# A change to a kernel

A Trainium2 kernel in Tile. Each change is traced through the code before it is run; then its result is given, and at the end why.

## The inputs

From the reference program:

~~~python
D_MODEL = 2048
BATCH = 1
SEQ = 512
DEPTH = 1
PLE_DIM = 256
ATTN_WIDTH = D_MODEL // 2
CONV_WIDTH = D_MODEL - ATTN_WIDTH
HEAD_DIM = 64
N_Q_HEADS = ATTN_WIDTH // HEAD_DIM
N_KV_HEADS = 4
GQA_GROUP = N_Q_HEADS // N_KV_HEADS
KV_WIDTH = N_KV_HEADS * HEAD_DIM
WINDOW = 128
BLOCK = 128
ROT_DIM = HEAD_DIM // 4
ROPE_THETA = 500000.0
CONV_K = 3
CONV_GROUPS = 16
EPS = 1e-6
NEG_INF = -1e30
SEG_WIDTHS = (ATTN_WIDTH, KV_WIDTH, KV_WIDTH, ATTN_WIDTH,
              CONV_WIDTH, CONV_WIDTH, CONV_WIDTH, CONV_WIDTH)
IN_WIDTH = sum(SEG_WIDTHS)
SPLITS = [int(v) for v in np.cumsum(SEG_WIDTHS)[:-1]]
kernel_name = "hymba_swa_sink_shortconv_ple"
_drawn_inputs = setup_inputs
def setup_inputs(seed: int = 0) -> dict:
    key = jax.random.key(seed)
    ks = jax.random.split(key, 16)
    f32 = jnp.float32
    nrm = lambda k, shape, scale: jax.random.normal(k, shape, f32) * scale
    return {
        "x": nrm(ks[0], (BATCH, SEQ, D_MODEL), 1.0),
        "p": nrm(ks[1], (DEPTH, BATCH, SEQ, PLE_DIM), 1.0),
        "norm_gain": 1.0 + nrm(ks[2], (DEPTH, D_MODEL), 0.02),
        "w_in": nrm(ks[3], (DEPTH, D_MODEL, IN_WIDTH), D_MODEL ** -0.5),
        "q_norm_gain": 1.0 + nrm(ks[4], (DEPTH, HEAD_DIM), 0.02),
        "k_norm_gain": 1.0 + nrm(ks[5], (DEPTH, HEAD_DIM), 0.02),
        "attn_sinks": nrm(ks[6], (DEPTH, N_Q_HEADS), 0.5),
        "conv_w": nrm(ks[7], (DEPTH, CONV_K, CONV_WIDTH), CONV_K ** -0.5),
        "w_out": nrm(ks[8], (DEPTH, D_MODEL, D_MODEL), D_MODEL ** -0.5),
        "ple_gate_norm_gain": 1.0 + nrm(ks[9], (DEPTH, D_MODEL), 0.02),
        "w_ple_gate": nrm(ks[10], (DEPTH, D_MODEL, D_MODEL), D_MODEL ** -0.5),
        "b_ple_gate": nrm(ks[11], (DEPTH, D_MODEL), 0.01),
        "w_ple_proj": nrm(ks[12], (DEPTH, PLE_DIM, D_MODEL), PLE_DIM ** -0.5),
        "ple_norm_gain": 1.0 + nrm(ks[13], (DEPTH, D_MODEL), 0.02),
    }
def setup_inputs(seed=0):
    import zlib
    import numpy as np
    out = dict(_drawn_inputs(seed))
    spreads = {}
    factors = {'norm_gain': 3.79,
     'q_norm_gain': 180.33,
     'k_norm_gain': 154.707,
     'attn_sinks': 200.0,
     'ple_gate_norm_gain': 200.0,
     'b_ple_gate': 200.0,
     'ple_norm_gain': 200.0}
    for name, (base, spread) in spreads.items():
        noise = np.random.default_rng([zlib.crc32(name.encode()), seed]).standard_normal(out[name].shape)
        drawn = base * np.exp(spread * noise) if base else spread * noise
        out[name] = __import__('jax').numpy.asarray(drawn.astype(out[name].dtype))
    for name, factor in factors.items():
        out[name] = (out[name] * factor).astype(out[name].dtype)
    return out
~~~

## The kernel

This version passes the check below.

~~~python
from contextlib import ExitStack
import numpy as np
import concourse.bass as bass
import concourse.tile as tile
from concourse import mybir
from concourse._compat import with_exitstack
F32 = mybir.dt.float32
F32R = mybir.dt.float32r
AF = mybir.ActivationFunctionType
ALU = mybir.AluOpType
P = 128
T = 512
D = 2048
KT = D // P
NB = T // P
HD = 64
NH = 16
NKV = 4
ROT = 16
EPS = 1e-6
NEG = -1e30
TQ, TK, TV, TGA, TCB, TCC, TCH, TGC = 0, 8, 10, 12, 20, 28, 36, 44
NIN = 52
def f32(ap):
    return ap.bitcast(F32)
@with_exitstack
def hymba_layer(ctx: ExitStack, tc: tile.TileContext, io):
    nc = tc.nc
    PSUM = bass.MemoryType.PSUM
    ctx.enter_context(tc.manual_schedule(engines={mybir.EngineType.PE}))
    const = ctx.enter_context(tc.tile_pool(name="const", bufs=1))
    big = ctx.enter_context(tc.tile_pool(name="big", bufs=65))
    wraw = ctx.enter_context(tc.tile_pool(name="wraw", bufs=3))
    wsp = ctx.enter_context(tc.tile_pool(name="wsp", bufs=2))
    ps_g = ctx.enter_context(tc.tile_pool(name="ps_g", bufs=2, space=PSUM))
    ps_s = ctx.enter_context(tc.tile_pool(name="ps_s", bufs=1, space=PSUM))
    ps_t = ctx.enter_context(tc.tile_pool(name="ps_t", bufs=2, space=PSUM))
    ps_o = ctx.enter_context(tc.tile_pool(name="ps_o", bufs=1, space=PSUM))
    ps_m = ctx.enter_context(tc.tile_pool(name="ps_m", bufs=1, space=PSUM))
    rowp = ctx.enter_context(tc.tile_pool(name="rowp", bufs=3))
    small = ctx.enter_context(tc.tile_pool(name="small", bufs=4))
    dram = ctx.enter_context(tc.tile_pool(name="dram", bufs=1, space=bass.MemoryType.DRAM))
    def cload(name, shape):
        t = const.tile(shape, F32, name=name)
        nc.gpsimd.dma_start(t, io[name])
        return t
    jobs = [io["w_ple_proj"][i] for i in range(4)]
    order = [TK, TK + 1, TV, TV + 1] + [TQ + i for i in range(8)]
    for i in range(8):
        order += [TCC + i, TCH + i, TCB + i]
    order += [TGA + i for i in range(8)] + [TGC + i for i in range(8)]
    jobs += [io["w_in"][t, hf] for t in order for hf in range(2)]
    jobs += [io["w_out"][t, hf] for t in range(KT) for hf in range(2)]
    jobs += [io["w_ple_gate"][t, hf] for t in range(KT) for hf in range(2)]
    raws, splits = {}, {}
    RAW_AHEAD, SPLIT_AHEAD = 2, 1
    def want(i):
        for j in range(min(i + RAW_AHEAD + 1, len(jobs))):
            if j not in raws:
                raws[j] = wraw.tile([P, 8, P], F32, name="raw")
                nc.sync.dma_start(raws[j], jobs[j])
        for j in range(min(i + SPLIT_AHEAD + 1, len(jobs))):
            if j not in splits:
                wh = wsp.tile([P, 8, P], F32R, name="wh")
                wl = wsp.tile([P, 8, P], F32R, name="wl")
                nc.scalar.copy(wh, raws[j])
                nc.vector.tensor_tensor(wl, raws[j], f32(wh), op=ALU.subtract)
                splits[j] = (wh, wl)
        return splits[i]
    def split_tile(src, scale=None, name="s"):
        h = big.tile([P, T], F32R, tag="big", name=name + "h")
        l = big.tile([P, T], F32R, tag="big", name=name + "l")
        if scale is None:
            nc.scalar.copy(h, src)
            nc.vector.tensor_tensor(l, src, f32(h), op=ALU.subtract)
        else:
            nc.scalar.activation(h, src, AF.Copy, scale=scale)
            nc.vector.scalar_tensor_tensor(l, src, scale, f32(h), op0=ALU.mult, op1=ALU.subtract)
        return h, l
    later = []
    clock = [0]
    def at(when, fn):
        later.append((when, len(later), fn))
    def tick():
        clock[0] += 1
        for item in sorted(x for x in later if x[0] <= clock[0]):
            later.remove(item)
            item[2]()
    def flush():
        while later:
            tick()
    def mm3(ps, wh, wl, ah, al, first, last):
        nc.tensor.matmul(ps, wh, ah, start=first, stop=False)
        nc.tensor.matmul(ps, wh, al, start=False, stop=False)
        nc.tensor.matmul(ps, wl, ah, start=False, stop=last)
    job = [4]
    def gemm_tile(acts):
        ps = ps_g.tile([P, T], F32, name="psg")
        for hf in range(2):
            wh, wl = want(job[0])
            job[0] += 1
            for kk in range(8):
                k = hf * 8 + kk
                mm3(ps, wh[:, kk, :], wl[:, kk, :], *acts[k], k == 0, k == KT - 1)
                if kk % 2:
                    tick()
        return ps
    start = ExitStack()
    stage = start.enter_context(tc.tile_pool(name="stage", bufs=2))
    pt = stage.tile([P, 2, T], F32, name="pt", bufs=1)
    nc.sync.dma_start(pt, io["p"])
    want(0)
    xt = []
    for k in range(KT):
        x_k = big.tile([P, T], F32, tag="big", name="x")
        (nc.scalar if k % 2 else nc.sync).dma_start(x_k, io["x"][k])
        xt.append(x_k)
    ident = cload("ident", [P, P])
    norm_g = cload("norm_gain", [P, KT])
    gate_g = cload("ple_gate_norm_gain", [P, KT])
    gate_b = cload("b_ple_gate", [P, KT])
    ple_g = cload("ple_norm_gain", [P, KT])
    ind = cload("ind", [P, 2])
    mask = cload("mask", [P, 2 * P])
    qg, kg = cload("q_norm_gain", [P, 2]), cload("k_norm_gain", [P, 2])
    sink = cload("attn_sinks", [P, NH])
    convw = cload("conv_w", [P, 3, 8])
    half_neg = const.tile([P, 16], F32, name="half_neg")
    nc.gpsimd.memset(half_neg, -0.5)
    ones2 = const.tile([P, 2], F32, name="ones2")
    nc.gpsimd.memset(ones2, 1.0)
    nsink = const.tile([P, NH], F32, name="nsink")
    nc.vector.tensor_scalar(nsink, sink, -1.0, None, op0=ALU.mult)
    def rstd(src, n, width, out):
        ms = small.tile([P, 16], F32, name="ms")
        nc.vector.tensor_scalar(ms[:, :width], src, 1.0 / n, EPS, op0=ALU.mult, op1=ALU.add)
        nc.gpsimd.tensor_tensor(out, ms[:, :width], half_neg[:, :width], op=ALU.pow)
    def rstd_rows(acc, n, name):
        pm = ps_m.tile([P, T], F32, name="psm")
        for b in range(NB):
            nc.tensor.matmul(pm[:, 2 * b : 2 * b + 2], acc[:, b * P : (b + 1) * P], ones2, start=True, stop=True)
        r = small.tile([P, NB], F32, name="r_" + name)
        rstd(pm[:, 0 : 2 * NB : 2], n, NB, r)
        rb = big.tile([P, NB, P], F32, tag="big", name="rb")
        nc.vector.tensor_copy(rb, r.unsqueeze(2).broadcast_to([P, NB, P]))
        pb = ps_m.tile([P, T], F32, name="psm")
        for b in range(NB):
            nc.tensor.transpose(pb[:, b * P : (b + 1) * P], rb[:, b, :], ident)
        out = rowp.tile([P, T], F32, tag="rows", name="rows_" + name)
        nc.scalar.copy(out, pb)
        return out
    pth = stage.tile([P, 2, T], F32R, name="pth", bufs=1)
    ptl = stage.tile([P, 2, T], F32R, name="ptl", bufs=1)
    nc.scalar.copy(pth, pt)
    nc.vector.tensor_tensor(ptl, pt, f32(pth), op=ALU.subtract)
    e_dram = dram.tile([KT, P, T], F32, name="e_dram")
    sumsq_e = rowp.tile([P, T], F32, tag="rows", name="sumsq_e")
    for i in range(KT):
        wh, wl = want(i // 4)
        ps = ps_g.tile([P, T], F32, name="psg")
        for k in range(2):
            b = (i % 4) * 2 + k
            mm3(ps, wh[:, b, :], wl[:, b, :], pth[:, k, :], ptl[:, k, :], k == 0, k == 1)
        e_i = stage.tile([P, T], F32, name="e_i")
        nc.scalar.copy(e_i, ps)
        nc.gpsimd.dma_start(e_dram[i], e_i)
        if i == 0:
            nc.gpsimd.tensor_tensor(sumsq_e, e_i, e_i, op=ALU.mult)
        else:
            sq = stage.tile([P, T], F32, name="sq_e")
            nc.gpsimd.tensor_tensor(sq, e_i, e_i, op=ALU.mult)
            nc.gpsimd.tensor_tensor(sumsq_e, sumsq_e, sq, op=ALU.add)
    acc = stage.tile([P, T], F32, name="acc_x", bufs=1)
    for k in range(KT):
        if k == 0:
            nc.scalar.activation(acc, xt[0], AF.Square)
        else:
            sq = stage.tile([P, T], F32, name="sq_x")
            nc.scalar.activation(sq, xt[k], AF.Square)
            nc.vector.tensor_tensor(acc, acc, sq, op=ALU.add)
    rx = rstd_rows(acc, D, "x")
    hs = []
    for k in range(KT):
        h_k = stage.tile([P, T], F32, name="h_k")
        nc.vector.scalar_tensor_tensor(h_k, xt[k], norm_g[:, k : k + 1], rx, op0=ALU.mult, op1=ALU.mult)
        hs.append(split_tile(h_k, name="hs"))
    re_rows = rstd_rows(sumsq_e, D, "e")
    start.close()
    mixraw = [None] * 16
    with ExitStack() as att:
        tab = att.enter_context(tc.tile_pool(name="tab", bufs=1))
        ap = att.enter_context(tc.tile_pool(name="ap", bufs=2))
        cw = att.enter_context(tc.tile_pool(name="cw", bufs=2))
        cos = tab.tile([P, T], F32, name="cos")
        sin = tab.tile([P, T], F32, name="sin")
        nc.gpsimd.dma_start(cos, io["cos"])
        nc.gpsimd.dma_start(sin, io["sin"])
        half = ROT // 2
        shuf = [i + half if i < half else i - half if i < ROT else i for i in range(32)]
        vv = tab.tile([P, NB, NKV, 2, HD], F32R, name="vv")
        nscale = tab.tile([P, NB, NH], F32, name="nscale")
        def head_sums(ps):
            sq = cw.tile([P, T], F32, tag="cw", name="sqh", bufs=4)
            nc.scalar.activation(sq, ps, AF.Square)
            pm = ps_m.tile([P, T], F32, name="psm")
            for b in range(NB):
                nc.tensor.matmul(pm[:, 2 * b : 2 * b + 2], sq[:, b * P : (b + 1) * P], ind, start=True, stop=True)
            return pm[:, : 2 * NB]
        def rotate(ps, g):
            t1 = cw.tile([P, T], F32, tag="cw", name="rot", bufs=4)
            sh = cw.tile([P, T], F32, tag="cw", name="shf", bufs=4)
            nc.vector.stream_shuffle(sh, ps, shuf)
            nc.vector.scalar_tensor_tensor(t1, ps, g[:, 0:1], cos, op0=ALU.mult, op1=ALU.mult)
            nc.vector.scalar_tensor_tensor(sh, sh, g[:, 1:2], sin, op0=ALU.mult, op1=ALU.mult)
            nc.vector.tensor_tensor(t1, t1, sh, op=ALU.add)
            return t1
        khh, kll = [None] * NKV, [None] * NKV
        for t in range(2):
            ps = gemm_tile(hs)
            sums = head_sums(ps)
            kr = rotate(ps, kg)
            r = small.tile([P, 2 * NB], F32, name="rk")
            rstd(sums, HD, 2 * NB, r)
            def finish_k(t=t, kr=kr, r=r):
                rb = cw.tile([P, NB, 2, HD], F32, tag="cw", name="rkb", bufs=4)
                nc.vector.tensor_copy(
                    rb, r.rearrange("p (b h) -> p b h", h=2).unsqueeze(3).broadcast_to([P, NB, 2, HD])
                )
                pb = ps_m.tile([P, T], F32, name="psm")
                for b in range(NB):
                    nc.tensor.transpose(pb[:, b * P : (b + 1) * P], rb[:, b].rearrange("p h d -> p (h d)"), ident)
                nc.vector.tensor_tensor(kr, kr, pb, op=ALU.mult)
                for hf in range(2):
                    j = 2 * t + hf
                    own, oth = slice(hf * HD, hf * HD + HD), slice((1 - hf) * HD, (1 - hf) * HD + HD)
                    khh[j] = big.tile([P, T], F32R, tag="big", name="khh")
                    kll[j] = big.tile([P, T], F32R, tag="big", name="kll")
                    nc.scalar.copy(khh[j][own], kr[own])
                    nc.scalar.copy(khh[j][oth], kr[own])
                    nc.vector.tensor_tensor(kll[j][own], kr[own], f32(khh[j][own]), op=ALU.subtract)
                    nc.vector.tensor_tensor(kll[j][oth], kr[own], f32(khh[j][own]), op=ALU.subtract)
            at(clock[0] + 5, finish_k)
        for t in range(2):
            ps = gemm_tile(hs)
            vt = cw.tile([P, T], F32, tag="cw", name="vt", bufs=4)
            nc.scalar.copy(vt, ps)
            def finish_v(t=t, vt=vt):
                pb = ps_m.tile([P, T], F32, name="psm")
                for b in range(NB):
                    nc.tensor.transpose(pb[:, b * P : (b + 1) * P], vt[:, b * P : (b + 1) * P], ident)
                src = pb.rearrange("p (b j d) -> p b j d", b=NB, j=2)
                hi, lo = vv[:, :, 2 * t : 2 * t + 2, 0, :], vv[:, :, 2 * t : 2 * t + 2, 1, :]
                nc.scalar.copy(hi, src)
                nc.vector.tensor_tensor(lo, src, f32(hi), op=ALU.subtract)
            at(clock[0] + 2, finish_v)
        qst = [None] * NH
        def q_tile(t):
            ps = gemm_tile(hs)
            sums = head_sums(ps)
            rstd(sums.rearrange("p (b h) -> p b h", h=2), HD, 2 * NB, nscale[:, :, 2 * t : 2 * t + 2])
            qr = rotate(ps, qg)
            for hf in range(2):
                own, oth = slice(hf * HD, hf * HD + HD), slice((1 - hf) * HD, (1 - hf) * HD + HD)
                st = big.tile([P, T], F32R, tag="big", name="qst")
                nc.scalar.copy(st[own], qr[own])
                nc.vector.tensor_tensor(st[oth], qr[own], f32(st[own]), op=ALU.subtract)
                qst[2 * t + hf] = st
        def q_scale(j):
            sl = nscale[:, :, 4 * j : 4 * j + 4]
            nc.vector.tensor_scalar(sl, sl, -(HD**-0.5), None, op0=ALU.mult)
        def attention(j, n, when):
            lo = 0 if n else P
            kw = 2 * P - lo
            cell = {}
            def scores():
                sc = ps_s.tile([P, 4, 2 * P], F32, name="pss")
                for r in range(4):
                    q = qst[4 * j + r][:, n * P : (n + 1) * P]
                    ks = slice(n * P + lo - P, (n + 1) * P)
                    nc.tensor.matmul(sc[:, r, lo:], q, khh[j][:, ks], start=True, stop=False)
                    nc.tensor.matmul(sc[:, r, lo:], q, kll[j][:, ks], start=False, stop=True)
                t = ap.tile([P, 4, 2 * P], F32, name="prob")
                negm = small.tile([P, 4], F32, name="negm")
                sums = small.tile([P, 4], F32, name="sums")
                sk = small.tile([P, 4], F32, name="sk")
                for r in range(4):
                    h = 4 * j + r
                    nc.vector.tensor_tensor_reduce(
                        t[:, r, lo:], sc[:, r, lo:], mask[:, lo:], nscale[:, n, h : h + 1], nsink[:, h : h + 1],
                        ALU.add, ALU.min, negm[:, r : r + 1],
                    )
                for r in range(4):
                    nc.scalar.activation(
                        t[:, r, lo:], t[:, r, lo:], AF.Exp, scale=-1.0, bias=negm[:, r : r + 1],
                        accum_out=sums[:, r : r + 1],
                    )
                nc.vector.tensor_tensor(sk, sink[:, 4 * j : 4 * j + 4], negm, op=ALU.add)
                nc.scalar.activation(sk, sk, AF.Exp)
                nc.vector.tensor_tensor(sums, sums, sk, op=ALU.add)
                nc.vector.reciprocal(sums, sums)
                for r in range(4):
                    nc.vector.tensor_scalar(t[:, r, lo:], t[:, r, lo:], sums[:, r : r + 1], None, op0=ALU.mult)
                cell["t"] = t
            def turn():
                cell["pt"] = []
                for kt in range(lo // P, 2):
                    pt_ = ps_t.tile([P, T], F32, name="pst")
                    for r in range(4):
                        nc.tensor.transpose(
                            pt_[:, r * P : (r + 1) * P], cell["t"][:, r, kt * P : (kt + 1) * P], ident
                        )
                    h = ap.tile([P, T], F32R, name="pth_a", bufs=2)
                    l = ap.tile([P, T], F32R, name="ptl_a", bufs=2)
                    nc.scalar.copy(h, pt_)
                    nc.vector.tensor_tensor(l, pt_, f32(h), op=ALU.subtract)
                    cell["pt"].append((n - 1 + kt, h, l))
            def values():
                po = ps_o.tile([P, 4, P], F32, name="pso")
                pts = cell["pt"]
                for i, (b, h, l) in enumerate(pts):
                    w = vv[:, b, j].rearrange("p s d -> p (s d)")
                    nc.tensor.matmul(po, w, h, start=i == 0, stop=False)
                    nc.tensor.matmul(po, w, l, start=False, stop=i == len(pts) - 1)
                up = cw.tile([P, 4, P], F32, tag="cw", name="up", bufs=4)
                nc.scalar.copy(up[HD:], po[HD:])
                for r in range(4):
                    m = 2 * j + r // 2
                    if mixraw[m] is None:
                        mixraw[m] = big.tile([P, T], F32, tag="big", name="attn")
                    hf = r % 2
                    nc.vector.tensor_tensor(
                        mixraw[m][hf * HD : (hf + 1) * HD, n * P : (n + 1) * P], po[:HD, r, :], up[HD:, r, :], op=ALU.add
                    )
            at(when, scores)
            at(when + 6, turn)
            at(when + 9, values)
        for t in range(8):
            q_tile(t)
            if t % 2:
                q_scale(t // 2)
        t0 = clock[0] + 4
        for u in range(NKV * NB):
            attention(u // NB, u % NB, t0 + 11 * u)
        for i in range(8):
            ps = gemm_tile(hs)
            zc = cw.tile([P, T], F32, tag="cw", name="zc", bufs=4)
            nc.scalar.copy(zc, ps)
            ps = gemm_tile(hs)
            u = cw.tile([P, T + 2], F32, tag="u", name="u", bufs=2)
            nc.gpsimd.memset(u[:, 0:2], 0.0)
            nc.vector.tensor_tensor(u[:, 2:], ps, zc, op=ALU.mult)
            y = big.tile([P, T], F32, tag="big", name="yconv")
            nc.vector.tensor_scalar(y, u[:, 0:T], convw[:, 0, i : i + 1], None, op0=ALU.mult)
            for s in (1, 2):
                nc.vector.scalar_tensor_tensor(
                    y, u[:, s : s + T], convw[:, s, i : i + 1], y, op0=ALU.mult, op1=ALU.add
                )
            ps = gemm_tile(hs)
            nc.vector.tensor_tensor(y, ps, y, op=ALU.mult)
            mixraw[8 + i] = y
        flush()
        mix = []
        for i in range(16):
            ps = gemm_tile(hs)
            s = cw.tile([P, T], F32, tag="cw", name="gate", bufs=4)
            nc.scalar.activation(s, ps, AF.Silu)
            nc.vector.tensor_tensor(s, s, mixraw[i], op=ALU.mult)
            mix.append(split_tile(s, name="mix"))
    fin = ctx.enter_context(tc.tile_pool(name="fin", bufs=2))
    sumsq = rowp.tile([P, T], F32, tag="rows", name="sumsq_x2")
    x2_dram = dram.tile([KT, P, T], F32, name="x2_dram")
    x2s = []
    for i in range(KT):
        xr = fin.tile([P, T], F32, name="xr")
        nc.sync.dma_start(xr, io["x"][i])
        ps = gemm_tile(mix)
        x2 = fin.tile([P, T], F32, name="x2")
        nc.vector.tensor_tensor(x2, ps, xr, op=ALU.add)
        nc.gpsimd.dma_start(x2_dram[i], x2)
        x2s.append(split_tile(x2, gate_g[:, i : i + 1], name="x2s"))
        if i == 0:
            nc.scalar.activation(sumsq, x2, AF.Square)
        else:
            sq = fin.tile([P, T], F32, name="sq2", bufs=1)
            nc.scalar.activation(sq, x2, AF.Square)
            nc.vector.tensor_tensor(sumsq, sumsq, sq, op=ALU.add)
    rows = {}
    def norm2():
        rows["x2"] = rstd_rows(sumsq, D, "x2")
    at(clock[0] + 4, norm2)
    for i in range(KT):
        e_i = fin.tile([P, T], F32, name="e_r")
        x2 = fin.tile([P, T], F32, name="x2r")
        nc.sync.dma_start(e_i, e_dram[i])
        nc.sync.dma_start(x2, x2_dram[i])
        nc.vector.scalar_tensor_tensor(e_i, e_i, ple_g[:, i : i + 1], re_rows, op0=ALU.mult, op1=ALU.mult)
        ps = gemm_tile(x2s)
        g = fin.tile([P, T], F32, name="g")
        parts = [slice(0, T)] if i < KT - 1 else [slice(0, T // 2), slice(T // 2, T)]
        for c in parts:
            nc.vector.tensor_tensor(g[:, c], ps[:, c], rows["x2"][:, c], op=ALU.mult)
            nc.scalar.activation(g[:, c], g[:, c], AF.Sigmoid, bias=gate_b[:, i : i + 1])
            nc.vector.tensor_tensor(g[:, c], g[:, c], e_i[:, c], op=ALU.mult)
            nc.vector.tensor_tensor(g[:, c], g[:, c], x2[:, c], op=ALU.add)
            nc.gpsimd.dma_start(io["out"][i][:, c], g[:, c])
def _layout(inputs):
    a = {k: np.asarray(v) for k, v in inputs.items()}
    def ktiles(w):
        k, n = w.shape
        w = w.reshape(2, k // 256, P, n // P, P).transpose(3, 0, 2, 1, 4)
        return np.ascontiguousarray(w).reshape(n // P, 2, P, k // 256, P)
    def cols(v):
        return np.ascontiguousarray(v.reshape(-1, P).T)
    half = ROT // 2
    partner = np.arange(HD)
    partner[:half], partner[half:ROT] = np.arange(half, ROT), np.arange(half)
    inv = np.power(500000.0, -np.arange(half) * 2.0 / ROT).astype(np.float32)
    ang = (np.arange(T, dtype=np.float32)[None, :] * inv[:, None]).astype(np.float64)
    cos, sin = np.ones((HD, T)), np.zeros((HD, T))
    cos[:half], cos[half:ROT] = np.cos(ang), np.cos(ang)
    sin[:half], sin[half:ROT] = -np.sin(ang), np.sin(ang)
    qi, ki = np.arange(P)[:, None], np.arange(P)[None, :]
    wp = a["w_ple_proj"][0].reshape(2, P, 4, 4, P).transpose(2, 1, 3, 0, 4)
    return {
        "x": np.ascontiguousarray(a["x"][0].T).reshape(KT, P, T),
        "p": np.ascontiguousarray(a["p"][0, 0].T.reshape(2, P, T).transpose(1, 0, 2)),
        "w_in": ktiles(a["w_in"][0]),
        "w_out": ktiles(a["w_out"][0]),
        "w_ple_gate": ktiles(a["w_ple_gate"][0]),
        "w_ple_proj": np.ascontiguousarray(wp).reshape(4, P, 8, P),
        "norm_gain": cols(a["norm_gain"][0]),
        "ple_gate_norm_gain": cols(a["ple_gate_norm_gain"][0]),
        "b_ple_gate": cols(a["b_ple_gate"][0]),
        "ple_norm_gain": cols(a["ple_norm_gain"][0]),
        "q_norm_gain": np.stack([np.tile(a["q_norm_gain"][0], 2), np.tile(a["q_norm_gain"][0][partner], 2)], 1),
        "k_norm_gain": np.stack([np.tile(a["k_norm_gain"][0], 2), np.tile(a["k_norm_gain"][0][partner], 2)], 1),
        "attn_sinks": np.tile(a["attn_sinks"], (P, 1)),
        "conv_w": np.ascontiguousarray(a["conv_w"][0].reshape(3, 8, P).transpose(2, 0, 1)),
        "cos": np.tile(cos, (2, 1)).astype(np.float32),
        "sin": np.tile(sin, (2, 1)).astype(np.float32),
        "mask": np.concatenate([np.where(ki > qi, 0.0, NEG), np.where(ki <= qi, 0.0, NEG)], 1).astype(np.float32),
        "ident": np.eye(P, dtype=np.float32),
        "ind": (np.arange(P)[:, None] // HD == np.arange(2)[None, :]).astype(np.float32),
    }
def build(arrays):
    import concourse.bacc as bacc
    nc = bacc.Bacc("TRN2", target_bir_lowering=False, num_devices=1)
    io = {
        n: nc.dram_tensor(f"in_{n}", v.shape, mybir.dt.from_np(v.dtype), kind="ExternalInput").ap()
        for n, v in arrays.items()
    }
    io["out"] = nc.dram_tensor("out_t", (KT, P, T), F32, kind="ExternalOutput").ap()
    with tile.TileContext(nc) as tc:
        hymba_layer(tc, io)
    return nc
def kernel(**inputs):
    from concourse.bass_utils import run_bass_kernel_spmd
    arrays = _layout(inputs)
    nc = build(arrays)
    r = run_bass_kernel_spmd(nc, [{f"in_{n}": v for n, v in arrays.items()}], core_ids=[0])
    out = r.results[0]["out_t"].reshape(D, T)
    return np.ascontiguousarray(out.T).reshape(1, T, D)
~~~

## The check

Each version is built for the chip and then run in the instruction-level simulator with its race detector on. The run must end, and the outputs must be finite and agree with the reference within bounds. A version can fail by a data race, a semaphore race, a deadlock, NaN or inf, wrong values, a read of memory that it has not written, or a refusal by the build. The simulator fills memory that was never written with NaN and refuses most reads of bytes that still belong to an earlier tile. Tile gives a tile its slot at its first write; tiles of one tag take their slots in the order in which the code first writes them, while other ready work may be reordered; a deadlock over slots is found when the kernel is built. The race detector takes semaphore waits and drains, with what follows from them, as order. Queue order serves between TensorE's matmuls and transposes, except in the row-tile case below; on another engine it does not order a compute instruction's write after an earlier compute instruction's read, whatever the distance. It also counts as data races, when nothing orders them, two engines on one PSUM bank and 32-partition quadrant, reads included; two matmuls from different row tiles of one tiling mode into one bank and quadrant; and two Pool instructions in which different Q7 cores both read or both write the same 16 partitions, the cores being counted from each operand's start partition. A wait on an engine's compute instruction covers its earlier compute instructions. Most reads of SBUF or PSUM bytes last written under another tensor's name are refused, padding included.

## Change 1, to the kernel above

~~~diff
--- before.py
+++ after.py
@@ -29,7 +29,7 @@
     PSUM = bass.MemoryType.PSUM
     ctx.enter_context(tc.manual_schedule(engines={mybir.EngineType.PE}))
     const = ctx.enter_context(tc.tile_pool(name="const", bufs=1))
-    big = ctx.enter_context(tc.tile_pool(name="big", bufs=65))
+    big = ctx.enter_context(tc.tile_pool(name="big", bufs=64))
     wraw = ctx.enter_context(tc.tile_pool(name="wraw", bufs=3))
     wsp = ctx.enter_context(tc.tile_pool(name="wsp", bufs=2))
     ps_g = ctx.enter_context(tc.tile_pool(name="ps_g", bufs=2, space=PSUM))
@@ -44,13 +44,14 @@
         t = const.tile(shape, F32, name=name)
         nc.gpsimd.dma_start(t, io[name])
         return t
-    jobs = [io["w_ple_proj"][i] for i in range(4)]
-    order = [TK, TK + 1, TV, TV + 1] + [TQ + i for i in range(8)]
+    order = [TQ + i for i in range(8)]
     for i in range(8):
         order += [TCC + i, TCH + i, TCB + i]
     order += [TGA + i for i in range(8)] + [TGC + i for i in range(8)]
+    jobs = [io["w_kv"][i] for i in range(8)]
     jobs += [io["w_in"][t, hf] for t in order for hf in range(2)]
     jobs += [io["w_out"][t, hf] for t in range(KT) for hf in range(2)]
+    jobs += [io["w_ple_proj"][i] for i in range(4)]
     jobs += [io["w_ple_gate"][t, hf] for t in range(KT) for hf in range(2)]
     raws, splits = {}, {}
     RAW_AHEAD, SPLIT_AHEAD = 2, 1
@@ -93,35 +94,34 @@
         nc.tensor.matmul(ps, wh, ah, start=first, stop=False)
         nc.tensor.matmul(ps, wh, al, start=False, stop=False)
         nc.tensor.matmul(ps, wl, ah, start=False, stop=last)
-    job = [4]
+    job = [0]
+    def next_job():
+        job[0] += 1
+        return want(job[0] - 1)
     def gemm_tile(acts):
         ps = ps_g.tile([P, T], F32, name="psg")
         for hf in range(2):
-            wh, wl = want(job[0])
-            job[0] += 1
+            wh, wl = next_job()
             for kk in range(8):
                 k = hf * 8 + kk
                 mm3(ps, wh[:, kk, :], wl[:, kk, :], *acts[k], k == 0, k == KT - 1)
                 if kk % 2:
                     tick()
         return ps
+    norm_g = const.tile([P, KT], F32, name="norm_gain")
+    nc.scalar.dma_start(norm_g, io["norm_gain"])
     start = ExitStack()
     stage = start.enter_context(tc.tile_pool(name="stage", bufs=2))
-    pt = stage.tile([P, 2, T], F32, name="pt", bufs=1)
-    nc.sync.dma_start(pt, io["p"])
-    want(0)
     xt = []
     for k in range(KT):
-        x_k = big.tile([P, T], F32, tag="big", name="x")
-        (nc.scalar if k % 2 else nc.sync).dma_start(x_k, io["x"][k])
+        x_k = stage.tile([P, T], F32, name="x", bufs=6)
+        nc.scalar.dma_start(x_k, io["x"][k])
         xt.append(x_k)
     ident = cload("ident", [P, P])
-    norm_g = cload("norm_gain", [P, KT])
     gate_g = cload("ple_gate_norm_gain", [P, KT])
     gate_b = cload("b_ple_gate", [P, KT])
     ple_g = cload("ple_norm_gain", [P, KT])
     ind = cload("ind", [P, 2])
-    mask = cload("mask", [P, 2 * P])
     qg, kg = cload("q_norm_gain", [P, 2]), cload("k_norm_gain", [P, 2])
     sink = cload("attn_sinks", [P, NH])
     convw = cload("conv_w", [P, 3, 8])
@@ -139,7 +139,7 @@
         pm = ps_m.tile([P, T], F32, name="psm")
         for b in range(NB):
             nc.tensor.matmul(pm[:, 2 * b : 2 * b + 2], acc[:, b * P : (b + 1) * P], ones2, start=True, stop=True)
-        r = small.tile([P, NB], F32, name="r_" + name)
+        r = const.tile([P, NB], F32, name="r_" + name)
         rstd(pm[:, 0 : 2 * NB : 2], n, NB, r)
         rb = big.tile([P, NB, P], F32, tag="big", name="rb")
         nc.vector.tensor_copy(rb, r.unsqueeze(2).broadcast_to([P, NB, P]))
@@ -148,49 +148,37 @@
             nc.tensor.transpose(pb[:, b * P : (b + 1) * P], rb[:, b, :], ident)
         out = rowp.tile([P, T], F32, tag="rows", name="rows_" + name)
         nc.scalar.copy(out, pb)
-        return out
-    pth = stage.tile([P, 2, T], F32R, name="pth", bufs=1)
-    ptl = stage.tile([P, 2, T], F32R, name="ptl", bufs=1)
-    nc.scalar.copy(pth, pt)
-    nc.vector.tensor_tensor(ptl, pt, f32(pth), op=ALU.subtract)
-    e_dram = dram.tile([KT, P, T], F32, name="e_dram")
-    sumsq_e = rowp.tile([P, T], F32, tag="rows", name="sumsq_e")
-    for i in range(KT):
-        wh, wl = want(i // 4)
-        ps = ps_g.tile([P, T], F32, name="psg")
-        for k in range(2):
-            b = (i % 4) * 2 + k
-            mm3(ps, wh[:, b, :], wl[:, b, :], pth[:, k, :], ptl[:, k, :], k == 0, k == 1)
-        e_i = stage.tile([P, T], F32, name="e_i")
-        nc.scalar.copy(e_i, ps)
-        nc.gpsimd.dma_start(e_dram[i], e_i)
-        if i == 0:
-            nc.gpsimd.tensor_tensor(sumsq_e, e_i, e_i, op=ALU.mult)
-        else:
-            sq = stage.tile([P, T], F32, name="sq_e")
-            nc.gpsimd.tensor_tensor(sq, e_i, e_i, op=ALU.mult)
-            nc.gpsimd.tensor_tensor(sumsq_e, sumsq_e, sq, op=ALU.add)
+        return r, out
     acc = stage.tile([P, T], F32, name="acc_x", bufs=1)
+    hs = []
+    kv_ps = [pool.tile([P, T], F32, name=nm) for pool, nm in ((ps_g, "psg"), (ps_t, "pst")) for _ in range(2)]
     for k in range(KT):
+        if k % 2 == 0:
+            wh, wl = next_job()
+        hs.append(split_tile(xt[k], norm_g[:, k : k + 1], name="hs"))
+        for t in range(4):
+            b = (k % 2) * 4 + t
+            mm3(kv_ps[t], wh[:, b, :], wl[:, b, :], *hs[k], k == 0, k == KT - 1)
         if k == 0:
             nc.scalar.activation(acc, xt[0], AF.Square)
         else:
             sq = stage.tile([P, T], F32, name="sq_x")
             nc.scalar.activation(sq, xt[k], AF.Square)
             nc.vector.tensor_tensor(acc, acc, sq, op=ALU.add)
-    rx = rstd_rows(acc, D, "x")
-    hs = []
-    for k in range(KT):
-        h_k = stage.tile([P, T], F32, name="h_k")
-        nc.vector.scalar_tensor_tensor(h_k, xt[k], norm_g[:, k : k + 1], rx, op0=ALU.mult, op1=ALU.mult)
-        hs.append(split_tile(h_k, name="hs"))
-    re_rows = rstd_rows(sumsq_e, D, "e")
+    want(job[0])
+    rx_tok, rx = rstd_rows(acc, D, "x")
+    rx2 = rowp.tile([P, T], F32, tag="rows", name="rows_xx")
+    nc.vector.tensor_tensor(rx2, rx, rx, op=ALU.mult)
+    rx2_tok = const.tile([P, NB], F32, name="rx2_tok")
+    nc.vector.tensor_tensor(rx2_tok, rx_tok, rx_tok, op=ALU.mult)
     start.close()
     mixraw = [None] * 16
     with ExitStack() as att:
         tab = att.enter_context(tc.tile_pool(name="tab", bufs=1))
         ap = att.enter_context(tc.tile_pool(name="ap", bufs=2))
         cw = att.enter_context(tc.tile_pool(name="cw", bufs=2))
+        mask = tab.tile([P, 2 * P], F32, name="mask")
+        nc.gpsimd.dma_start(mask, io["mask"])
         cos = tab.tile([P, T], F32, name="cos")
         sin = tab.tile([P, T], F32, name="sin")
         nc.gpsimd.dma_start(cos, io["cos"])
@@ -199,13 +187,18 @@
         shuf = [i + half if i < half else i - half if i < ROT else i for i in range(32)]
         vv = tab.tile([P, NB, NKV, 2, HD], F32R, name="vv")
         nscale = tab.tile([P, NB, NH], F32, name="nscale")
-        def head_sums(ps):
+        def head_scale(ps, out):
             sq = cw.tile([P, T], F32, tag="cw", name="sqh", bufs=4)
             nc.scalar.activation(sq, ps, AF.Square)
             pm = ps_m.tile([P, T], F32, name="psm")
             for b in range(NB):
                 nc.tensor.matmul(pm[:, 2 * b : 2 * b + 2], sq[:, b * P : (b + 1) * P], ind, start=True, stop=True)
-            return pm[:, : 2 * NB]
+            ms = small.tile([P, NB, 2], F32, name="msh")
+            sums = pm[:, : 2 * NB].rearrange("p (b h) -> p b h", h=2)
+            nc.vector.tensor_tensor(ms, sums, rx2_tok.unsqueeze(2).broadcast_to([P, NB, 2]), op=ALU.mult)
+            nc.vector.tensor_scalar(ms, ms, 1.0 / HD, EPS, op0=ALU.mult, op1=ALU.add)
+            nc.gpsimd.tensor_tensor(ms, ms, half_neg[:, : 2 * NB].rearrange("p (b h) -> p b h", h=2), op=ALU.pow)
+            nc.vector.tensor_tensor(out, ms, rx_tok.unsqueeze(2).broadcast_to([P, NB, 2]), op=ALU.mult)
         def rotate(ps, g):
             t1 = cw.tile([P, T], F32, tag="cw", name="rot", bufs=4)
             sh = cw.tile([P, T], F32, tag="cw", name="shf", bufs=4)
@@ -216,16 +209,14 @@
             return t1
         khh, kll = [None] * NKV, [None] * NKV
         for t in range(2):
-            ps = gemm_tile(hs)
-            sums = head_sums(ps)
+            ps = kv_ps[t]
             kr = rotate(ps, kg)
-            r = small.tile([P, 2 * NB], F32, name="rk")
-            rstd(sums, HD, 2 * NB, r)
+            r = small.tile([P, NB, 2], F32, name="rk")
+            def scale_k(ps=ps, r=r):
+                head_scale(ps, r)
             def finish_k(t=t, kr=kr, r=r):
                 rb = cw.tile([P, NB, 2, HD], F32, tag="cw", name="rkb", bufs=4)
-                nc.vector.tensor_copy(
-                    rb, r.rearrange("p (b h) -> p b h", h=2).unsqueeze(3).broadcast_to([P, NB, 2, HD])
-                )
+                nc.vector.tensor_copy(rb, r.unsqueeze(3).broadcast_to([P, NB, 2, HD]))
                 pb = ps_m.tile([P, T], F32, name="psm")
                 for b in range(NB):
                     nc.tensor.transpose(pb[:, b * P : (b + 1) * P], rb[:, b].rearrange("p h d -> p (h d)"), ident)
@@ -239,11 +230,11 @@
                     nc.scalar.copy(khh[j][oth], kr[own])
                     nc.vector.tensor_tensor(kll[j][own], kr[own], f32(khh[j][own]), op=ALU.subtract)
                     nc.vector.tensor_tensor(kll[j][oth], kr[own], f32(khh[j][own]), op=ALU.subtract)
-            at(clock[0] + 5, finish_k)
+            at(clock[0] + 1, scale_k)
+            at(clock[0] + 6, finish_k)
         for t in range(2):
-            ps = gemm_tile(hs)
             vt = cw.tile([P, T], F32, tag="cw", name="vt", bufs=4)
-            nc.scalar.copy(vt, ps)
+            nc.vector.tensor_tensor(vt, kv_ps[2 + t], rx, op=ALU.mult)
             def finish_v(t=t, vt=vt):
                 pb = ps_m.tile([P, T], F32, name="psm")
                 for b in range(NB):
@@ -256,8 +247,7 @@
         qst = [None] * NH
         def q_tile(t):
             ps = gemm_tile(hs)
-            sums = head_sums(ps)
-            rstd(sums.rearrange("p (b h) -> p b h", h=2), HD, 2 * NB, nscale[:, :, 2 * t : 2 * t + 2])
+            head_scale(ps, nscale[:, :, 2 * t : 2 * t + 2])
             qr = rotate(ps, qg)
             for hf in range(2):
                 own, oth = slice(hf * HD, hf * HD + HD), slice((1 - hf) * HD, (1 - hf) * HD + HD)
@@ -344,7 +334,7 @@
         for i in range(8):
             ps = gemm_tile(hs)
             zc = cw.tile([P, T], F32, tag="cw", name="zc", bufs=4)
-            nc.scalar.copy(zc, ps)
+            nc.vector.tensor_tensor(zc, ps, rx2, op=ALU.mult)
             ps = gemm_tile(hs)
             u = cw.tile([P, T + 2], F32, tag="u", name="u", bufs=2)
             nc.gpsimd.memset(u[:, 0:2], 0.0)
@@ -357,51 +347,67 @@
                 )
             ps = gemm_tile(hs)
             nc.vector.tensor_tensor(y, ps, y, op=ALU.mult)
+            nc.vector.tensor_tensor(y, y, rx, op=ALU.mult)
             mixraw[8 + i] = y
         flush()
         mix = []
         for i in range(16):
             ps = gemm_tile(hs)
             s = cw.tile([P, T], F32, tag="cw", name="gate", bufs=4)
-            nc.scalar.activation(s, ps, AF.Silu)
+            nc.vector.tensor_tensor(s, ps, rx, op=ALU.mult)
+            nc.scalar.activation(s, s, AF.Silu)
             nc.vector.tensor_tensor(s, s, mixraw[i], op=ALU.mult)
             mix.append(split_tile(s, name="mix"))
     fin = ctx.enter_context(tc.tile_pool(name="fin", bufs=2))
-    sumsq = rowp.tile([P, T], F32, tag="rows", name="sumsq_x2")
-    x2_dram = dram.tile([KT, P, T], F32, name="x2_dram")
-    x2s = []
+    def add_square(total, src, first):
+        if first:
+            nc.scalar.activation(total, src, AF.Square)
+        else:
+            sq = fin.tile([P, T], F32, name="sq", bufs=1)
+            nc.scalar.activation(sq, src, AF.Square)
+            nc.vector.tensor_tensor(total, total, sq, op=ALU.add)
+    sum_x2 = rowp.tile([P, T], F32, tag="rows", name="sum_x2")
+    x2, x2s = [], []
     for i in range(KT):
-        xr = fin.tile([P, T], F32, name="xr")
+        xr = fin.tile([P, T], F32, name="xr", bufs=1)
         nc.sync.dma_start(xr, io["x"][i])
         ps = gemm_tile(mix)
-        x2 = fin.tile([P, T], F32, name="x2")
-        nc.vector.tensor_tensor(x2, ps, xr, op=ALU.add)
-        nc.gpsimd.dma_start(x2_dram[i], x2)
-        x2s.append(split_tile(x2, gate_g[:, i : i + 1], name="x2s"))
-        if i == 0:
-            nc.scalar.activation(sumsq, x2, AF.Square)
-        else:
-            sq = fin.tile([P, T], F32, name="sq2", bufs=1)
-            nc.scalar.activation(sq, x2, AF.Square)
-            nc.vector.tensor_tensor(sumsq, sumsq, sq, op=ALU.add)
+        x2.append(fin.tile([P, T], F32, name="x2", bufs=KT))
+        nc.vector.tensor_tensor(x2[i], ps, xr, op=ALU.add)
+        x2s.append(split_tile(x2[i], gate_g[:, i : i + 1], name="x2s"))
+        add_square(sum_x2, x2[i], i == 0)
+    pt = fin.tile([P, 2, T], F32, name="g", bufs=1)
+    nc.sync.dma_start(pt, io["p"])
+    pts = [split_tile(pt[:, k, :], name="pt") for k in range(2)]
+    sum_e = rowp.tile([P, T], F32, tag="rows", name="sum_e")
+    es = []
+    for i in range(KT):
+        if i % 4 == 0:
+            wh, wl = next_job()
+        ps = ps_g.tile([P, T], F32, name="psg")
+        for k in range(2):
+            b = (i % 4) * 2 + k
+            mm3(ps, wh[:, b, :], wl[:, b, :], *pts[k], k == 0, k == 1)
+        es.append(big.tile([P, T], F32, tag="big", name="e"))
+        nc.scalar.copy(es[i], ps)
+        add_square(sum_e, es[i], i == 0)
     rows = {}
-    def norm2():
-        rows["x2"] = rstd_rows(sumsq, D, "x2")
-    at(clock[0] + 4, norm2)
+    def norms():
+        rows["x2"] = rstd_rows(sum_x2, D, "x2")[1]
+        rows["e"] = rstd_rows(sum_e, D, "e")[1]
+    at(clock[0] + 3, norms)
     for i in range(KT):
-        e_i = fin.tile([P, T], F32, name="e_r")
-        x2 = fin.tile([P, T], F32, name="x2r")
-        nc.sync.dma_start(e_i, e_dram[i])
-        nc.sync.dma_start(x2, x2_dram[i])
-        nc.vector.scalar_tensor_tensor(e_i, e_i, ple_g[:, i : i + 1], re_rows, op0=ALU.mult, op1=ALU.mult)
         ps = gemm_tile(x2s)
-        g = fin.tile([P, T], F32, name="g")
+        nc.vector.scalar_tensor_tensor(
+            es[i], es[i], ple_g[:, i : i + 1], rows["e"], op0=ALU.mult, op1=ALU.mult
+        )
+        g = fin.tile([P, 2, T], F32, name="g", bufs=1)[:, i % 2, :]
         parts = [slice(0, T)] if i < KT - 1 else [slice(0, T // 2), slice(T // 2, T)]
         for c in parts:
             nc.vector.tensor_tensor(g[:, c], ps[:, c], rows["x2"][:, c], op=ALU.mult)
             nc.scalar.activation(g[:, c], g[:, c], AF.Sigmoid, bias=gate_b[:, i : i + 1])
-            nc.vector.tensor_tensor(g[:, c], g[:, c], e_i[:, c], op=ALU.mult)
-            nc.vector.tensor_tensor(g[:, c], g[:, c], x2[:, c], op=ALU.add)
+            nc.vector.tensor_tensor(g[:, c], g[:, c], es[i][:, c], op=ALU.mult)
+            nc.vector.tensor_tensor(g[:, c], g[:, c], x2[i][:, c], op=ALU.add)
             nc.gpsimd.dma_start(io["out"][i][:, c], g[:, c])
 def _layout(inputs):
     a = {k: np.asarray(v) for k, v in inputs.items()}
@@ -419,12 +425,15 @@
     cos, sin = np.ones((HD, T)), np.zeros((HD, T))
     cos[:half], cos[half:ROT] = np.cos(ang), np.cos(ang)
     sin[:half], sin[half:ROT] = -np.sin(ang), np.sin(ang)
+    w_in = ktiles(a["w_in"][0])
+    kv = w_in[[TK, TK + 1, TV, TV + 1]].reshape(4, 2, P, 4, 2, P).transpose(1, 3, 2, 4, 0, 5)
     qi, ki = np.arange(P)[:, None], np.arange(P)[None, :]
     wp = a["w_ple_proj"][0].reshape(2, P, 4, 4, P).transpose(2, 1, 3, 0, 4)
     return {
         "x": np.ascontiguousarray(a["x"][0].T).reshape(KT, P, T),
         "p": np.ascontiguousarray(a["p"][0, 0].T.reshape(2, P, T).transpose(1, 0, 2)),
-        "w_in": ktiles(a["w_in"][0]),
+        "w_in": w_in,
+        "w_kv": np.ascontiguousarray(kv).reshape(8, P, 8, P),
         "w_out": ktiles(a["w_out"][0]),
         "w_ple_gate": ktiles(a["w_ple_gate"][0]),
         "w_ple_proj": np.ascontiguousarray(wp).reshape(4, P, 8, P),
~~~

### Trace

1. The hunks, in order.
- `big` goes from 65 to 64 slots.
- The job list gains `w_kv` (8 jobs, placed first), and `w_ple_proj` moves behind `w_out`.
- `job` starts at 0, and `next_job` is new.
- `norm_g` is loaded on the scalar queue. `x` moves from `big` to a 6-slot stage tag, and its loads are all on the scalar queue. `mask` moves to `tab`.
- `rstd_rows` keeps `r` in `const` and returns two values.
- The early e-block is removed. K and V are accumulated together in `kv_ps`, two `psg` tiles and two `pst` tiles, from un-normalised `hs`. `rx2` and `rx2_tok` are new.
- `head_sums` becomes `head_scale`, which writes a new `msh` tag. K uses deferred `scale_k` (+1) and `finish_k` (+6). `vt` is now a DVE multiply.
- Conv and gate multiply by `rx` or `rx2`.
- `fin` holds 16 `x2` tiles, `xr`, `sq` and a shared `g`. `es` and `pts` live in `big`. Both late norms run at +3.
- `_layout` builds `w_kv`.

2. SBUF space, bytes per partition. Fixed pools: big 64·2048 = 131072, wraw 12288, wsp 16384, rowp 6144, const about 1.2 KB, small about 0.9 KB, together about 168000. Attention adds tab 1024+2048+2048+8192+256 = 13568, ap 8192+4096+4096 = 16384 and cw 8192+4160 = 12352, which is 42304. The total is near 210300 against about 208 KiB. `fin` is 32768+2048+2048+4096 = 40960, less than attention. Stage is 12288+2048+4096. Space closes. PSUM is 2+2+2+1+1 = 8 banks, unchanged.

3. Is a 64-slot `big` enough? `hs` takes 32, K tiles 8 and `qst` 16, which is 56. Group 0 adds 2 `attn` tiles and `yconv` adds one per 24 ticks, while each finished group frees 6, so the peak is near 60. In the gate loop before the split at `i` the count is 32+2i+(15−i), and with the new pair 49+i, which is 64 at i=15. By then `hs` has also had its last read, because `s` comes from the last gemm. For the output gemm, mix 32 plus x2s 32 makes 64, again with mix finished at the last pair. Later, x2s 32 + pts 4 + es 16 + rb stays below 64. Closed.

4. Do the `x` loads stall? `x[6]` needs `x[0]`'s slot, and the readers of `x[0]` are `split_tile` and `Square` on ACT and DVE. The load sits on ACT's queue, but ACT is not under `manual_schedule`, so other ready ACT work can be placed ahead of the blocked DMA. The split of `x[0]` needs only `x[0]` and `norm_g`. Closed.

5. Weight indices. `w_kv` is `[4,2,P,4,2,P]` transposed by `(1,3,2,4,0,5)`: half, pair, partition, k within pair, tile, column. Reshaped to 8 jobs, job `k//2` has inner index `(k%2)*4+t`, as `b` has. Jobs 0–7 are consumed in 16 k-steps. The list matches the later consumers: 40 tiles of `w_in`, `w_out`, four `w_ple_proj`, gate. Closed.

6. Algebra. With h' = x·g, the true h is h'·rx. For K, `out = rx·(sum·rx²/HD+EPS)^-0.5`, which is correct. In conv, C·h is multiplied by `rx2` and B by `rx`, giving three factors for three projections. The gate is multiplied by rx before Silu. V is multiplied by rx. Values close.

7. Now the hand-over from `kv_ps` to the Q tiles. `ps_g` has bufs=2, and the comprehension puts `kv_ps[0]` and `kv_ps[1]` in it. Both are K tiles. Their readers are `rotate(ps, kg)`, traced at once, and `nc.scalar.activation(sq, ps, AF.Square)` inside `scale_k`, queued by `at(clock[0] + 1, scale_k)`. The clock is 0 here, because `tick()` runs only inside `gemm_tile` (and `flush`), and the first `gemm_tile` is that of `q_tile(0)`.

8. `q_tile(0)` opens `ps = ps_g.tile(...)`, the third `psg` tile. Its first matmul needs `kv_ps[0]`'s slot, and six matmuls precede tick 1. Can the Square run first although it is traced later? ACT is free to be scheduled ahead and the Square needs no later PE result, so PSUM alone is not a cycle. What remains is the slot for its output `sq`.

9. `sq` has tag `cw`, bufs=4. First writes of that tag up to it, in code order:
- t=0: `sh0`, `t1_0` (this is `kr0`).
- t=1: `sh1`, `t1_1` (`kr1`).
- V: `vt0`, `vt1`.
- Tick 1: `sq0`, `sq1`.
`sh0` and `sh1` are released after their rotates, and `vt0` and `vt1` take those two slots. The four slots then hold `kr0`, `kr1`, `vt0`, `vt1`. `sq0` needs one of them.

10. When does each leave? `vt0` and `vt1` are read by `nc.tensor.transpose(..., vt[...], ident)` in `finish_v`, at clock+2, so those transposes stand behind the first matmuls of `q_tile(0)` on PE. `kr0` and `kr1` are read in `finish_k` at tick 6 by `nc.vector.tensor_tensor(kr, kr, pb, ...)`, where `pb` comes from PE transposes further back still. PE is named in `manual_schedule(engines={mybir.EngineType.PE})`, so its order is the order of the code.

11. Could the order of slots escape this? `vt` is written before `q_tile(0)` is called and tiles of one tag are first written in code order, so `sq0` cannot go ahead of `vt0`. The first Q matmul cannot take the other `psg` slot, since `kv_ps[1]` has the same pending Square into `sq1`. The two `pst` slots belong to another pool. The cycle is complete: first Q matmul → release of `kv_ps[0]` → Square into `sq0` → a `cw` slot → `vt0`'s transpose on PE → first Q matmul.

12. Why the earlier form had no such cycle: `head_sums(ps)` was traced directly after its gemm, and the `vt` tiles came later, one per gemm, with ticks between. There `sq` was written before `rot`, and no Square waited behind two `vt` tiles. The new code postpones the Square by one tick but fills the tag first.

13. Remaining places. `pst` slots of `kv_ps[2]` and `kv_ps[3]` are freed by the immediate `vt` multiply, well before `turn`. `rowp` sees acc-free order `rows_x`, `rows_xx`, `sum_x2`, `sum_e`, `rows_x2`, `rows_e` on 3 slots: `rx` and `rx2` end with the gate loop, and `rows_e` can take `sum_x2`'s slot after its norm matmuls. The `g` tile with bufs=1 is allocated anew for each i and merely serialises. The `pow` on GpSimd has both inputs and the output in SBUF on the same partitions, so no Q7 core crosses. None of these fails earlier.

14. Ranking. The slot cycle of steps 8–11 does not depend on timing or on any choice of the scheduler: four `cw` slots are held by tiles whose last use stands behind a matmul that needs the fifth. It is met as a deadlock over slots when the kernel is built, before any value is computed. No competing fault was found. The forecast is a deadlock.

Verdict before the run: it deadlocks (chance of passing: 4 in 100).

### Result

The version deadlocked.

~~~text
DeadlockException: Deadlock detected!
Tile u_2149 (needed by I-2150, InstMemset from kernel.py::340) is waiting for a slot of tag 'u' (without tag= or offset=, a tile's tag is its name) of pool 'cw' (bufs=2); all of that tag's slots are held by u_1538, u_1848.
Tile wh_645 (needed by I-647, InstTensorCopy from kernel.py::67) is waiting for a slot of tag 'wh' (without tag= or offset=, a tile's tag is its name) of pool 'wsp' (bufs=2); all of that tag's slots are held by wh_474, wh_518.
Tile raw_768 (needed by I-769, InstDMACopy from kernel.py::62) is waiting for a slot of tag 'raw' (without tag= or offset=, a tile's tag is its name) of pool 'wraw' (bufs=3); all of that tag's slots are held by raw_516, raw_643, raw_738.
Tile psg_580 (needed by I-581, InstMatmult from kernel.py::94) is waiting for a slot of tag 'psg' (without tag= or offset=, a tile's tag is its name) of pool 'ps_g' (bufs=2); all of that tag's slots are held by psg_154, psg_155.
Tile sqh_587 (needed by I-588, InstActivation from kernel.py::192) is waiting for a slot of tag 'cw' of pool 'cw' (bufs=4); all of that tag's slots are held by rot_562, rot_569, vt_576, vt_578.
If the tiles on a line above must be live at the same time, raise bufs= for their tag or give some of them another tag.
  line 468, in kernel: nc = build(arrays)
  line 462, in build: with tile.TileContext(nc) as tc:
~~~

## Trying a fix

Steps 8–11 found it: sqh_587, behind psg_580, waits while rot_562, rot_569, vt_576 and vt_578 hold all four `cw` slots. The deferred `scale_k` set it off; each Square must be traced before the `vt` tiles and the first Q matmul.

~~~diff
--- before.py
+++ after.py
@@ -213,6 +213,5 @@
             kr = rotate(ps, kg)
             r = small.tile([P, NB, 2], F32, name="rk")
-            def scale_k(ps=ps, r=r):
-                head_scale(ps, r)
+            head_scale(ps, r)
             def finish_k(t=t, kr=kr, r=r):
                 rb = cw.tile([P, NB, 2, HD], F32, tag="cw", name="rkb", bufs=4)
@@ -231,5 +230,4 @@
                     nc.vector.tensor_tensor(kll[j][own], kr[own], f32(khh[j][own]), op=ALU.subtract)
                     nc.vector.tensor_tensor(kll[j][oth], kr[own], f32(khh[j][own]), op=ALU.subtract)
-            at(clock[0] + 1, scale_k)
             at(clock[0] + 6, finish_k)
         for t in range(2):
~~~

Both Squares and their `ind` matmuls now precede `q_tile(0)`, so `kv_ps` drains without it. Each `sq` leaves its `cw` slot after an already traced matmul; `vt` takes slots of finished tiles, and `rkb` follows `finish_v`. No tile is added, so space is unchanged. The `big` count, at most 64, `rowp` and the late `g` tiles recount cleanly; a fault beyond the build stop is the remaining risk. Chance of passing: 87 in 100.

The patched version passed the check.

The run confirms that tracing `head_scale(ps, r)` at once ends the deadlock and that the rest of the change passes; the patched version was not run on a chip. The patch cures the fault for the check but gives up the one-tick delay: the `ind` matmuls for K now precede the first Q matmul. "must be traced before" is too strong, since a slot for `sqh` outside `cw` would also break the cycle.

## Why change 1 failed

The deciding rule: tiles of one tag are first written in code order, a slot returns only after its tile's last use, and PE, under `manual_schedule`, runs in code order. In the kernel before the change, `head_sums(ps)` traced the Square directly after its gemm, and the ticks inside the later gemms traced the last reads of the earlier `kr` and `vt` tiles.

On a chip. The build stops while the instructions are being ordered, so no program exists and nothing reaches a chip.

The trace in hindsight. The forecast was right, and steps 7 to 11 decided it.

Step 5 is false in "40 tiles of `w_in`": `order` has 8 + 24 + 16 = 48 tiles, hence 96 jobs; the matching still holds.

Step 12 is inexact in "no Square waited behind two `vt` tiles": in the kernel before the change the Square of `q_tile(0)` is written after both. The second `finish_v` is due at 32 + 2 = 34, inside that gemm (ticks 33 to 40), so its transposes already stand ahead.

Step 13 is inexact in "`rx` and `rx2` end with the gate loop": the last reader of `rx2` is the `zc` multiply of the conv loop, and only `rx` is read in the gate loop. The slot order on `rowp` still closes.

The patched version settles that the remaining places of steps 2 to 6 and 13, outside the repaired lines, do not fail this check.

To carry over. When a reader of a PSUM tile is deferred behind later matmuls on an engine kept in code order, list the first writes of its output's tag and see whether every slot holder is released only by instructions behind the matmul that needs that PSUM slot.
